# A change to a kernel

A Trainium2 kernel in Tile for eight cores. Each change is traced through the code before it is run; then its result is given, and at the end why.

## The inputs

From the reference program:

~~~python
D_MODEL = 1024
BATCH = 1
SEQ = 512
DEPTH = 1
DEC_BATCH = 1
DEC_SEQ = 512
PAST_LEN = 128
GRID_W = 64
HA = 4
DK_A = 128
DV_A = 128
CONV_K = 5
CHUNK = 64
HB = 8
DH_B = 64
WIN_ROWS = 8
WIN_COLS = 16
N_EXPERTS = 16
EC_FACTOR = 2
D_EXPERT = 2048
RMS_EPS = 1e-6
N_MOD = 6
A_QKV_W = HA * DK_A * 2 + HA * DV_A
A_Z_W = HA * DV_A
A_W = HA * DV_A
B_W = HB * DH_B
IN_WIDTHS = (A_QKV_W, A_Z_W, 2 * HA, 2 * HA, B_W, B_W, B_W, D_MODEL, D_MODEL)
IN_WIDTH = sum(IN_WIDTHS)
kernel_name = "hybrid_deltanet_natten_ec_moe_encoder"
_drawn_inputs = setup_float32
def setup_float32(seed: int = 0) -> dict:
    key = jax.random.key(0)
    ks = jax.random.split(key, 24)
    nrm = lambda k, shp, s: jax.random.normal(k, shp, jnp.float32) * s
    dt = jnp.exp(jax.random.uniform(ks[10], (DEPTH, 2, HA), jnp.float32,
                                    minval=float(np.log(1e-3)), maxval=float(np.log(1e-1))))
    return {
        "x_prompt": nrm(ks[0], (BATCH, SEQ, D_MODEL), 1.0),
        "x_sample": nrm(ks[1], (DEC_BATCH, DEC_SEQ, D_MODEL), 1.0),
        "c_prompt": nrm(ks[2], (BATCH, D_MODEL), 1.0),
        "c_sample": nrm(ks[3], (DEC_BATCH, D_MODEL), 1.0),
        "w_ada": nrm(ks[4], (DEPTH, D_MODEL, N_MOD * D_MODEL), D_MODEL ** -0.5),
        "b_ada": nrm(ks[5], (DEPTH, N_MOD * D_MODEL), 0.02),
        "norm1_g": 1.0 + nrm(ks[6], (DEPTH, D_MODEL), 0.02),
        "w_in": nrm(ks[7], (DEPTH, D_MODEL, IN_WIDTH), D_MODEL ** -0.5),
        "conv_w": nrm(ks[8], (DEPTH, CONV_K, A_QKV_W), CONV_K ** -0.5),
        "a_log": jnp.log(jax.random.uniform(ks[9], (DEPTH, 2, HA), jnp.float32, minval=1.0, maxval=16.0)),
        "dt_bias": dt + jnp.log(-jnp.expm1(-dt)),
        "gn_w": 1.0 + nrm(ks[11], (DEPTH, DV_A), 0.02),
        "rpb": nrm(ks[12], (DEPTH, HB, 2 * WIN_ROWS - 1, 2 * WIN_COLS - 1), 0.02),
        "w_oa": nrm(ks[13], (DEPTH, A_W, D_MODEL), A_W ** -0.5),
        "w_ob": nrm(ks[14], (DEPTH, B_W, D_MODEL), B_W ** -0.5),
        "w_out": nrm(ks[15], (DEPTH, D_MODEL, D_MODEL), D_MODEL ** -0.5),
        "norm2_g": 1.0 + nrm(ks[16], (DEPTH, D_MODEL), 0.02),
        "w_router": nrm(ks[17], (DEPTH, D_MODEL, N_EXPERTS), D_MODEL ** -0.5),
        "w_gate": nrm(ks[18], (DEPTH, N_EXPERTS, D_MODEL, D_EXPERT), D_MODEL ** -0.5),
        "w_up": nrm(ks[19], (DEPTH, N_EXPERTS, D_MODEL, D_EXPERT), D_MODEL ** -0.5),
        "w_down": nrm(ks[20], (DEPTH, N_EXPERTS, D_EXPERT, D_MODEL), D_EXPERT ** -0.5),
        "final_g": 1.0 + nrm(ks[21], (D_MODEL,), 0.02),
    }
def setup_float32(seed=0):
    import zlib
    import numpy as np
    out = dict(_drawn_inputs(seed))
    spreads = {}
    factors = {'norm1_g': 3.298, 'gn_w': 4.468, 'rpb': 7.283, 'norm2_g': 2.814, 'final_g': 2.756}
    for name, (base, spread) in spreads.items():
        noise = np.random.default_rng([zlib.crc32(name.encode()), seed]).standard_normal(out[name].shape)
        drawn = base * np.exp(spread * noise) if base else spread * noise
        out[name] = __import__('jax').numpy.asarray(drawn.astype(out[name].dtype))
    for name, factor in factors.items():
        out[name] = (out[name] * factor).astype(out[name].dtype)
    return out
def setup_inputs():
    return {k: jnp.asarray(v).astype(jnp.bfloat16) for k, v in setup_float32(0).items()}
~~~

## The kernel

This version passes the check below. Parts that the changes do not touch are left out, as marked.

~~~python
import numpy as np
import concourse.bass as bass
from concourse import mybir
F32 = mybir.dt.float32
BF = mybir.dt.bfloat16
F16 = mybir.dt.float16
AF = mybir.ActivationFunctionType
ALU = mybir.AluOpType
AX = mybir.AxisListType.X
RG = [list(range(8))]
EPS = 1e-6
NEG = -1.0e30
def input_shard_spec():
    e8 = ("core_a", "core_b", "hbm")
    h4 = ("core_b", "hbm")
    return {
        "w_ada": (None, None, e8),
        "b_ada": (None, e8),
        "a_log": (None, None, h4),
        "dt_bias": (None, None, h4),
        "rpb": (None, h4, None, None),
        "w_gate": (None, e8, None, None),
# ... lines 23 to 25 left out
def _consts():
# ... lines 27 to 44 left out
    iot = np.tile(i[None, :].astype(np.float64), (n, 1))
# ... lines 46 to 59 left out
        for el in range(2):
            percore[p, 2 * p + el, 8 + el * 128: 8 + (el + 1) * 128] = 1.0
    return c16, clv, c32, percore
def kernel(tc, ins, outs):
    nc = tc.nc
    V, S, T, G, SY = nc.vector, nc.scalar, nc.tensor, nc.gpsimd, nc.sync
# ... lines 66 to 75 left out
    P = es.enter_context(tc.tile_pool(name="P", bufs=1))
    PS = es.enter_context(tc.tile_pool(name="PS", bufs=1, space=bass.MemoryType.PSUM))
    W = es.enter_context(tc.tile_pool(name="W", bufs=1))
    def mm(out, lhsT, rhs, start=True, stop=True, **kw):
        return T.matmul(out, lhsT, rhs, start=start, stop=stop, **kw)
    FR = mybir.dt.float32r
    cnt = [0]
    def ps(shape, tag="mm"):
        cnt[0] += 1
        return PS.tile(shape, F32, name=f"ps{cnt[0]}", tag=tag, bufs={"mm": 4, "nt": 2, "oacc": 1, "sm": 1}[tag])
    def wt(tag="w", dtype=BF, shape=(128, 4096)):
        cnt[0] += 1
        return W.tile(list(shape), dtype, name=f"w{cnt[0]}", tag=tag, bufs=9 if tag == "w" else 1)
    def r4(ap):
        return ap.rearrange("p (t f) -> p t f", t=4)
    def b4(ap):
        return ap.unsqueeze(1).to_broadcast([128, 4, 128])
    def warm(n, tag, dep):
        w_ = ps([128, 512], tag=tag)
        for i in range(n):
            m_ = mm(w_[:], C16[:, 0:128], C16[:, 0:512])
            if i == 0:
                after(m_, dep)
    def after(inst, dep):
        tc.add_manual_dep(inst.ins, dep.ins.name, mybir.DependencyInfo(mybir.DependencyClass.Sync, mybir.DependencyReason.DATA), reason="order")
    def preload(name, dep):
        i_ = S.preload_act_table_set(name)
        after(i_, dep)
        return i_
    PC = P.tile([128, 264], F32, name="PC")
    C16 = P.tile([128, c16n.shape[1]], F16, name="C16")
    C32 = P.tile([128, c32n.shape[1]], F32, name="C32")
    vecA = P.tile([64, 128], BF, name="vecA")
    V.memset(vecA[:], 0.0)
    vecB = P.tile([64, 128], BF, name="vecB")
# ... lines 111 to 117 left out
    def rows(eng, dst, r, nme):
        src = ins[nme]
        n = src.shape[1] // 128
        eng.dma_start(out=dst[r:r + n, :], in_=src[0].rearrange("(k p) -> k p", p=128))
    rows(SY, vecA, 0, "c_prompt")
    rows(S, vecA, 8, "c_sample")
    S.dma_start(out=C16[:], in_=c16d[:])
    for half in range(2):
        for q in range(2):
            SY.dma_start(out=xt[q][:, half * 2:half * 2 + 2, :], in_=xsrc[q][:, half * 2:half * 2 + 2, :])
    for half in range(2):
        SY.dma_start(out=adaw[half], in_=asrc[:, half * 4:half * 4 + 4, :])
    rows(S, vecA, 16, "b_ada")
    S.dma_start(out=PC[:], in_=pcd[bass.ds(pid, 1)].rearrange("o p f -> (o p) f"))
    rows(S, vecB, 0, "norm1_g")
    S.dma_start(out=C32[:], in_=c32d[:])
# ... lines 134 to 138 left out
    BASES = (0, 512, 1024, 1536, 2064, 2576, 3088)
    wA = wt()
    win = {bi: wA[:, bi * 1024:(bi + 1) * 1024].rearrange("p (k n) -> p k n", k=8) for bi in range(4)}
    def loadwin(bi):
        SY.dma_start(out=win[bi], in_=w_in[:, :, bass.ds(BASES[bi] + hd * 128, 128)])
# ... lines 144 to 147 left out
    IOT = C16[:, 384:512]
    J2 = C16[0:62, 512:766].rearrange("p (h y) -> p h y", h=2)
    I32 = C32[:, 0:128]
    ONE32 = C32[:, 128:256]
    U32 = [C32[:, 256:384], C32[:, 384:512]]
    NM = C32[:, 512:576]
    SA, SB, S64 = PC[:, 0:1], PC[:, 1:2], PC[:, 2:3]
    epst = P.tile([128, 4], F32, name="epst")
# ... lines 156 to 159 left out
    MH = P.tile([128, 4], F32, name="MH")
    V.memset(MH[:], -0.5)
    EB, ONEB, LQB, EB4 = epst[:, 0:1], epst[:, 1:2], epst[:, 2:3], epst[:, 3:4]
    def rsqrt(out, in_, scale, tmp, bias2=None, eps=None):
        S.activation(tmp, in_, AF.Ln, bias=EB if eps is None else eps, scale=scale)
        if bias2 is None:
            S.activation(out, tmp, AF.Exp, scale=-0.5)
        else:
            S.activation(out, tmp, AF.Exp, scale=-0.5, bias=bias2)
    Mc = tc.tile_pool(name="M", bufs=1)
    M = Mc.__enter__()
    rpbt = M.tile([15, 2, 31], BF, name="rpbt")
    G.dma_start(out=rpbt[:], in_=ins["rpb"][0].rearrange("h a b -> a h b"))
    adt = M.tile([128, 4], BF, name="adt")
    G.dma_start(out=adt[:, 0:2], in_=ins["a_log"][0].rearrange("d o -> o d").to_broadcast([128, 2]))
    G.dma_start(out=adt[:, 2:4], in_=ins["dt_bias"][0].rearrange("d o -> o d").to_broadcast([128, 2]))
    LVt = M.tile([128, 1792], F16, name="LVt")
    LV = [LVt[:, 0:896].rearrange("p (l f) -> p l f", l=7), LVt[:, 896:1792].rearrange("p (l f) -> p l f", l=7)]
    Ec = tc.tile_pool(name="E", bufs=1)
    E = Ec.__enter__()
    ib = E.tile([128, 3, 128], BF, name="ib")
    V.tensor_copy(out=ib[:, 2, :], in_=I16)
    pv = ps([128, 64])
    mm(pv[:], vecA[:], ib[0:64, 2, 0:64])
    vT = M.tile([128, 64], F32, name="vT")
    V.tensor_copy(out=vT[:], in_=pv[:])
    ba_b = vT[:, 16:22]
    ec = E.tile([128, 16], F32, name="ec")
    S.activation(ec[:], vT[:, 0:16], AF.Tanh, scale=0.5)
    V.scalar_tensor_tensor(out=ec[:], in0=ec[:], scalar=1.0, in1=vT[:, 0:16], op0=ALU.add, op1=ALU.mult)
    sct = E.tile([128, 2, 16], F16, name="sct")
    V.tensor_copy(out=sct[:, 0, :], in_=ec[:])
    V.tensor_tensor(out=sct[:, 1, :], in0=ec[:], in1=sct[:, 0, :], op=ALU.subtract)
# ... lines 193 to 199 left out
    mown = P.tile([128, 6, 2], F32, name="mown")
    mhi = E.tile([128, 6, 2], F32, name="mhi")
    V.tensor_reduce(out=mhi[:], in_=pa[:].rearrange("p j e q -> p j q e"), axis=AX, op=ALU.add)
    V.scalar_tensor_tensor(out=mown[:], in0=mhi[:], scalar=0.5, in1=ba_b.unsqueeze(2).to_broadcast([128, 6, 2]), op0=ALU.mult, op1=ALU.add)
    mall = P.tile([128, 8, 12], F32, name="mall")
    def allgather(dst, src, pat="R p f -> S p R f", kind="repeat"):
        with tc.collective(replica_groups=RG, shared_outs=[dst], sems=1) as cc:
            (recv,) = cc.sems
            inc = cc.remote_dma_broadcast_einops(dst, src, remote_sem=recv, **{kind: pat})
            cc.wait_inc(recv, inc, acquire=[dst])
    allgather(mall[:], mown[:].rearrange("p a b -> p (a b)"))
    def gate(dst, src):
        V.tensor_copy(out=dst, in_=src)
    V.tensor_scalar(out=ib[:, 0, :], in0=I16, scalar1=SA, scalar2=None, op0=ALU.mult)
    V.tensor_scalar(out=ib[:, 1, :], in0=I16, scalar1=SB, scalar2=None, op0=ALU.mult)
    ss = E.tile([128, 8], F32, name="ss")
    junk = E.tile([128, 1024], BF, name="junk", bufs=2)
    t32 = E.tile([128, 8, 512], F32, name="t32")
    rs4 = E.tile([128, 8], F32, name="rs4")
    rt4 = E.tile([128, 4], F32, name="rt4")
    rrow = E.tile([128, 512], F32, name="rrow")
    prs = ps([128, 512], tag="oacc")
    for half in range(2):
        for q in range(2):
            for t in (2 * half, 2 * half + 1):
                if t < 3:
                    S.activation(junk[:], xt[q][:, t, :], AF.Square, accum_out=ss[:, 4 * q + t:4 * q + t + 1])
                else:
                    junkv = E.tile([128, 1024], BF, name="junkv", bufs=2)
# ... lines 229 to 231 left out
        V.tensor_scalar(out=rs4[:, hs], in0=ss[:, hs], scalar1=SA, scalar2=None, op0=ALU.mult)
        V.scalar_tensor_tensor(out=rs4[:, hs], in0=ss[:, 4 + 2 * half:6 + 2 * half], scalar=SB, in1=rs4[:, hs], op0=ALU.mult, op1=ALU.add)
        V.tensor_scalar(out=rt4[:, hs], in0=rs4[:, hs], scalar1=1.0 / 1024, scalar2=EPS, op0=ALU.mult, op1=ALU.add)
# ... lines 235 to 239 left out
        V.tensor_copy(out=rrow[:, half * 256:(half + 1) * 256], in_=prs[:, half * 256:(half + 1) * 256])
    pvb_ = ps([128, 64], tag="sm")
    mm(pvb_[:], vecB[:], ib[0:64, 2, 0:64])
    vB = M.tile([128, 64], F32, name="vB")
    V.tensor_copy(out=vB[:], in_=pvb_[:])
    g1, g2, gnw, cw = vB[:, 0:8], vB[:, 8:16], vB[:, 16:17], vB[:, 17:32]
    mods = mall[:].rearrange("p r (j q) -> p (r j) q", q=2)
    ms = P.tile([128, 48], F32, name="ms")
    V.tensor_scalar(out=ms[:], in0=mods[:, :, 0], scalar1=SA, scalar2=None, op0=ALU.mult)
    V.scalar_tensor_tensor(out=ms[:], in0=mods[:, :, 1], scalar=SB, in1=ms[:], op0=ALU.mult, op1=ALU.add)
    A1 = P.tile([128, 8], F32, name="A1")
    V.scalar_tensor_tensor(out=A1[:], in0=ms[:, 8:16], scalar=1.0, in1=g1, op0=ALU.add, op1=ALU.mult)
    xps = []
    for k in range(8):
        pt = ps([128, 512], tag="mm" if k < 4 or k > 5 else "nt")
# ... lines 255 to 267 left out
    wvb = M.tile([128, 8, 144], BF, name="wvb")
# ... lines 269 to 275 left out
    wr = P.tile([128, 8, 16], BF, name="wr")
    G.tensor_copy(out=wr[0:1, 0, 0:1], in_=mall[0:1, 0, 0:1])
    SY.dma_start(out=wr[:], in_=ins["w_router"][0].rearrange("(k p) n -> p k n", p=128))
    xot = W.tile([128, 4096], BF, name="xot", tag="l0")
# ... lines 280 to 282 left out
    sgtt = W.tile([128, 2048], F32, name="sgt", tag="l1")
    sgt = sgtt[:].rearrange("p (g f) -> p g f", g=16)
    exrt = W.tile([128, 2048], F32, name="exr", tag="l2")
    exrA = exrt[:, 0:1024].rearrange("p (r f) -> p r f", r=8)
    exrBt = P.tile([128, 1024], F32, name="exrB")
    exrs = [exrA, exrBt[:].rearrange("p (r f) -> p r f", r=8)]
    A2 = P.tile([128, 8, 2], F32, name="A2")
    A2o = P.tile([128, 8], F32, name="A2o")
    HP = [hT[:].rearrange("p (k f) -> p k f", k=8), hL[:].rearrange("p (k f) -> p k f", k=8)]
# ... lines 292 to 304 left out
    NEGM = []
    for d in range(2):
        t_ = M.tile([128, 128], F32, name=f"ng{d}")
        V.tensor_scalar(out=t_[:], in0=U32[d], scalar1=1.0, scalar2=-NEG, op0=ALU.subtract, op1=ALU.mult)
        NEGM.append(t_)
    U16 = [U16f]
    U16b = M.tile([128, 128], F16, name="U16b")
    V.tensor_copy(out=U16b[:], in_=U32[1])
    U16.append(U16b[:])
    IN16 = M.tile([128, 128], F16, name="IN16")
    V.tensor_scalar(out=IN16[:], in0=I16, scalar1=-1.0, scalar2=None, op0=ALU.mult)
    ONEr = M.tile([128, 128], FR, name="ONEr")
    V.tensor_copy(out=ONEr[:], in_=ONE32)
    NOD = M.tile([128, 128], F32, name="NOD")
    V.tensor_scalar(out=NOD[:], in0=I32, scalar1=-1.0, scalar2=1.0, op0=ALU.mult, op1=ALU.add)
    gnh = M.tile([128, 1], F32, name="gnh")
    after(V.tensor_scalar(out=gnh[:], in0=gnw, scalar1=0.5, scalar2=None, op0=ALU.mult), lastmod)
    vTg2 = P.tile([128, 8], F32, name="vTg2")
    after(V.tensor_copy(out=vTg2[:], in_=g2), lastmod)
    dtb = M.tile([128, 2], F32, name="dtb")
    after(V.tensor_copy(out=dtb[:], in_=adt[:, 2:4]), lastmod)
    nea = M.tile([128, 2], F32, name="nea")
    after(S.activation(nea[:], adt[:, 0:2], AF.Exp), lastmod)
    rpT = M.tile([62, 15], BF, name="rpT")
    pr = ps([62, 15], tag="sm")
    mm(pr[:], rpbt[:].rearrange("a h b -> a (h b)"), ib[0:15, 2, 0:15])
    after(V.tensor_copy(out=rpT[:], in_=pr[:]), lastmod)
    TB = M.tile([128, 15, 64], BF, name="TB")
# ... lines 333 to 351 left out
    ch = []
    def chunk(gsrc=None):
        c = len(ch)
        tg = order[c]
        t_ = W2.tile([128, 4096], BF, name=f"v{c}", tag="v", bufs=4) if tg == "v" else wt(tg)
        el, j = c // 12, c % 12
        if j < 8:
            v_ = t_[:].rearrange("p (k n) -> p k n", k=8)
            src = (wg_src if j % 2 == 0 else wu_src)[el][:, :, (j // 2) * 512:(j // 2 + 1) * 512]
        else:
            v_ = t_[:].rearrange("p (k n) -> p k n", k=4)
            src = wd_src[el][:, (j - 8) * 4:(j - 7) * 4, :]
        if gsrc is not None:
            G.tensor_copy(out=t_[0:1, 0:1], in_=gsrc)
        SY.dma_start(out=v_, in_=src)
        ch.append(v_)
    for _ in range(3):
        chunk()
    hown = M.tile([128, 2, 8, 128], F16, name="hown")
    Ec.__exit__(None, None, None)
    Dc = tc.tile_pool(name="D", bufs=1)
    D = Dc.__enter__()
    def dt(name, shape=(128, 512), dtype=F32, tag=None, bufs=1):
        cnt[0] += 1
        return D.tile(list(shape), dtype, name=f"{name}_{cnt[0]}", tag=tag or name, bufs=bufs)
    def proj(bi, tag="mm"):
        p_ = ps([128, 512], tag=tag)
        for k in range(8):
            for e in range(2):
                mm(p_[:], win[bi][:, k, :], HP[e][:, k, :], start=k == 0 and e == 0, stop=k == 7 and e == 1)
        return p_
    tanhs = []
    def conv(bi, p_):
        a = dt("pc", bufs=2)
        V.tensor_scalar(out=a[:], in0=p_[:], scalar1=cw[:, bi * 5 + 2:bi * 5 + 3], scalar2=None, op0=ALU.mult)
        for s_ in (-2, -1, 1, 2):
            lo, hi = max(0, -s_), 512 - max(0, s_)
            V.scalar_tensor_tensor(out=a[:, lo:hi], in0=p_[:, lo + s_:hi + s_], scalar=cw[:, bi * 5 + 2 + s_:bi * 5 + 3 + s_],
                                   in1=a[:, lo:hi], op0=ALU.mult, op1=ALU.add)
        th = dt("th", bufs=2)
        tanhs.append(S.activation(th[:], a[:], AF.Tanh, scale=0.5))
        y = dt(f"y{bi}")
        V.scalar_tensor_tensor(out=y[:], in0=th[:], scalar=1.0, in1=a[:], op0=ALU.add, op1=ALU.mult)
        return y
# ... lines 396 to 416 left out
    V.scalar_tensor_tensor(out=zs[:], in0=thz[:], scalar=1.0, in1=pz[:], op0=ALU.add, op1=ALU.mult)
# ... lines 418 to 422 left out
        V.tensor_copy(out=ba16[:, :, 2 * j:2 * j + 2].rearrange("p c t -> p t c"), in_=pvbs[j][:, :, 128:144])
# ... lines 424 to 426 left out
        V.tensor_copy(out=bt[:, d, :], in_=ba16[:, bass.ds(hd + 4 * d, 1), :].rearrange("p o t -> p (o t)"))
        V.tensor_scalar(out=al[:, d, :], in0=ba16[:, bass.ds(hd + 8 + 4 * d, 1), :].rearrange("p o t -> p (o t)"),
                        scalar1=dtb[:, d:d + 1], scalar2=None, op0=ALU.add)
    beta = dt("beta", (128, 2, 4))
    tb_ = S.activation(beta[:], bt[:], AF.Tanh, scale=0.5)
    V.tensor_scalar(out=beta[:], in0=beta[:], scalar1=0.5, scalar2=0.5, op0=ALU.mult, op1=ALU.add)
# ... lines 433 to 435 left out
    for half in range(2):
# ... lines 437 to 443 left out
    def natten():
        pq = proj(4, "nt")
        q32 = dt("pe", bufs=2)
        V.tensor_scalar(out=q32[:], in0=pq[:], scalar1=0.125, scalar2=None, op0=ALU.mult)
# ... lines 448 to 455 left out
        S.copy(out=kb[:, 0, :], in_=pk_[:])
        V.tensor_tensor(out=kb[:, 1, :], in0=pk_[:], in1=kb[:, 0, :], op=ALU.subtract)
        yield
        yield
        exB = M.tile([128, 8, 128], F32, name="exB")
        prev = None
        PTq = {}
        def tail(i, pe, dg):
            ptp = ps([128, 4, 128], "nt")
            for t in range(4):
                T.transpose(ptp[:, t, :], pe[:, t * 128:(t + 1) * 128], I32)
            if i % 2 == 0:
                PTq[i // 2] = dt("PT", (128, 4, 2, 128))
            (V.tensor_copy if i % 2 else S.copy)(out=PTq[i // 2][:, :, i % 2, :], in_=ptp[:])
# ... lines 470 to 500 left out
    def gates():
        for g4 in range(4):
            pg = ps([128, 4, 128], "oacc")
            for f in range(4):
                for k in range(8):
                    for e in range(2):
                        mm(pg[:, f, :], wgt[g4][:, k, f * 128:(f + 1) * 128], hown[:, e, k, :], start=k == 0 and e == 0, stop=k == 7 and e == 1)
                if f % 2 == 1 and f < 3:
                    yield
            S.copy(out=sgt[:, g4 * 4:(g4 + 1) * 4, :], in_=pg[:])
            yield
    def xresid():
        ibs = dt("ibs", (128, 2, 128), BF)
        V.tensor_scalar(out=ibs[:, 0, :], in0=I16, scalar1=SA, scalar2=None, op0=ALU.mult)
        V.tensor_scalar(out=ibs[:, 1, :], in0=I16, scalar1=SB, scalar2=None, op0=ALU.mult)
        for half in range(2):
            p_ = ps([128, 4, 128], "nt")
            for f in range(4):
                for q in range(2):
                    k = half * 4 + f
                    mm(p_[:, f, :], xot[:, q * 1024 + k * 128:q * 1024 + (k + 1) * 128], ibs[:, q, :], start=q == 0, stop=q == 1)
            S.copy(out=xown[:, half * 512:(half + 1) * 512], in_=p_[:].rearrange("p a b -> p (a b)"))
            yield
    def fillers():
        yield from natten()
        yield from xresid()
    fill = fillers()
    gfill = gates()
    def fl(n=1):
        for _ in range(0):
            next(fill, None)
# ... lines 532 to 541 left out
        V.tensor_tensor(out=ys[bi][:], in0=ys[bi][:], in1=rn[:], op=ALU.mult)
# ... lines 543 to 545 left out
    after(S.activation(aa[:], al[:], AF.Abs), pl6)
    S.activation(aa[:], aa[:], AF.Exp, scale=-1.0)
    S.activation(aa[:], aa[:], AF.Ln, bias=ONEB)
    V.scalar_tensor_tensor(out=aa[:], in0=al[:], scalar=0.0, in1=aa[:], op0=ALU.max, op1=ALU.add)
    gg = dt("gg", (128, 2, 4))
    for d in range(2):
        V.tensor_scalar(out=gg[:, d, :], in0=aa[:, d, :], scalar1=nea[:, d:d + 1], scalar2=-1.0, op0=ALU.mult, op1=ALU.mult)
    gh = dt("gh", (128, 2, 2, 4), F16)
    V.tensor_copy(out=gh[:, 0], in_=gg[:])
    V.tensor_tensor(out=gh[:, 1], in0=gg[:], in1=gh[:, 0], op=ALU.subtract)
    pgc = ps([128, 2, 8], tag="sm")
    for d in range(2):
        mm(pgc[:, d, 0:4], U32[d], gg[:, d, :])
        mm(pgc[:, d, 4:8], ONE32, gg[:, d, :])
    gc = dt("gc", (128, 2, 8))
    V.tensor_copy(out=gc[:], in_=pgc[:])
# ... lines 562 to 564 left out
    V.tensor_tensor(out=kpc[:], in0=gc[:, :, 4:8], in1=gc[:, :, 0:4], op=ALU.subtract)
# ... lines 566 to 568 left out
    V.tensor_scalar(out=beg[:], in0=beg[:], scalar1=-1.0, scalar2=None, op0=ALU.mult)
# ... lines 570 to 577 left out
    V.tensor_tensor(out=r4(kk[:]), in0=pkk[:], in1=b4(NOD[:]), op=ALU.mult)
    S.copy(out=qk[:], in_=pqk[:].rearrange("p t f -> p (t f)"))
    fl()
    qg, qkd, M16, A32, dds = [], [], [], [], []
    def late(d):
        dd, em = dds[d]
        G.tensor_tensor(out=dd[:], in0=qk[:], in1=dd[:], op=ALU.mult)
        qkd.append(dd)
        G.tensor_tensor(out=em[:], in0=qn[:], in1=em[:], op=ALU.mult)
        qg.append(em)
        G.tensor_tensor(out=r4(A32[d][:]), in0=r4(A32[d][:]), in1=b4(I32), op=ALU.add)
    for d in range(2):
        prb = ps([128, 512])
        for t in range(4):
            for e in range(2):
                mm(prb[:, t * 128:(t + 1) * 128], gh[:, e, d, t:t + 1].to_broadcast([128, 128]), U16[d], start=e == 0, stop=e == 1)
        dd = dt("ed", bufs=4)
        for t in range(4):
# ... lines 596 to 601 left out
        for t in range(4):
            sl = slice(t * 128, (t + 1) * 128)
            V.scalar_tensor_tensor(out=m32[:, sl], in0=kk[:, sl], scalar=beta[:, d, t:t + 1], in1=dd[:, sl], op0=ALU.mult, op1=ALU.mult)
        m_ = dt(f"M{d}", dtype=F16)
        S.copy(out=m_[:], in_=m32[:])
# ... lines 607 to 610 left out
    def level(d, lv):
        cm = dt(f"cm{d}", dtype=F16, bufs=2)
        (G if lv > 2 else V).tensor_tensor(out=r4(cm[:]), in0=r4(M16[d][:]), in1=b4(LV[d][:, lv, :]), op=ALU.mult)
        return cm
    X, XT = [None, None], [None, None]
    I4 = b4(I16)
    for d in range(2):
        pw = ps([128, 512])
        cm = level(d, 0)
        for t in range(4):
            sl = slice(t * 128, (t + 1) * 128)
            mm(pw[:, sl], cm[:, sl], I16)
        x_ = dt(f"X{d}", dtype=F16, bufs=2)
        xt_ = dt(f"XT{d}", dtype=F16, bufs=2)
        V.tensor_tensor(out=r4(x_[:]), in0=I4, in1=r4(cm[:]), op=ALU.subtract)
        V.tensor_tensor(out=r4(xt_[:]), in0=I4, in1=r4(pw[:]), op=ALU.subtract)
# ... lines 627 to 629 left out
    def tokens():
        for nme, src in (("k", kn), ("v", yv)):
            p_ = ps([128, 4, 128])
            for t in range(4):
                T.transpose(p_[:, t, :], src[:, t * 128:(t + 1) * 128], I32)
            for d in range(2):
                if nme == "k":
                    for lst, cf, tg in ((kpr, kpc, "kpr"), (kbg, beg, "kbg")):
                        a = dt(f"{tg}{d}", (128, 4, 128), tag={"kpr0": "kk", "kbg0": "qk", "kpr1": "y0"}.get(f"{tg}{d}"))
                        V.tensor_tensor(out=a[:], in0=p_[:], in1=cf[:, d, :].unsqueeze(2).to_broadcast([128, 4, 128]), op=ALU.mult)
                        lst.append(a)
                elif d == 0:
# ... lines 642 to 646 left out
    for lv in range(1, 7):
        ws = []
        for d in range(2):
            pw = ps([128, 512])
            cm = level(d, lv)
            for t in range(4):
                sl = slice(t * 128, (t + 1) * 128)
                mm(pw[:, sl], cm[:, sl], XT[d][:, sl])
            w_ = dt(f"W{d}", dtype=F16)
# ... lines 656 to 658 left out
        for d in range(2):
            w_ = ws[d]
            pz_ = ps([128, 512])
            for t in range(4):
                sl = slice(t * 128, (t + 1) * 128)
                mm(pz_[:, sl], w_[:, sl], X[d][:, sl])
            xn_ = dt(f"X{d}", dtype=F16, bufs=2)
            V.tensor_tensor(out=xn_[:], in0=X[d][:], in1=pz_[:], op=ALU.subtract)
            py = ps([128, 512])
            for t in range(4):
                sl = slice(t * 128, (t + 1) * 128)
                mm(py[:, sl], X[d][:, sl], w_[:, sl], start=True, stop=d == 0)
                if d:
                    mm(py[:, sl], IN16[:], XT[d][:, sl], start=False, stop=True)
            xtn = dt(f"XT{d}", dtype=F16, bufs=2) if lv < 6 else dt("pc", bufs=2)
            if d:
                S.mul(out=xtn[:], in_=py[:], mul=-1.0)
            else:
                V.tensor_tensor(out=xtn[:], in0=XT[d][:], in1=py[:], op=ALU.subtract)
            XT[d] = xtn
            X[d] = xn_
# ... lines 680 to 685 left out
    for d in range(2):
        pr_ = ps([128, 512])
        for t in range(4):
            sl = slice(t * 128, (t + 1) * 128)
            mm(pr_[:, sl], A32[d][:, sl], XT[d][:, sl])
        rt = dt(f"M{d}", dtype=F16)
        V.tensor_tensor(out=r4(rt[:]), in0=I4, in1=r4(pr_[:]), op=ALU.subtract)
        prs_.append(rt)
    fl()
    for d in range(2):
        px_ = ps([128, 512])
        for t in range(4):
            sl = slice(t * 128, (t + 1) * 128)
            mm(px_[:, sl], XT[d][:, sl], I32, start=True, stop=False)
            mm(px_[:, sl], prs_[d][:, sl], X[d][:, sl], start=False, stop=True)
        x1_ = dt("th", bufs=2)
        S.copy(out=x1_[:], in_=px_[:])
# ... lines 703 to 705 left out
    for d in range(2):
        pw = ps([128, 512])
        for t in range(4):
            sl = slice(t * 128, (t + 1) * 128)
            mm(pw[:, sl], kbg[d][:, t, :], X[d][:, sl])
        w_ = dt("sr", bufs=2)
# ... lines 712 to 715 left out
    g1c = P.tile([128, 8], F32, name="g1c")
    V.tensor_scalar(out=g1c[:], in0=ms[:, 16:24], scalar1=0.5, scalar2=None, op0=ALU.mult)
    for q in range(2):
        V.scalar_tensor_tensor(out=A2[:, :, q], in0=mods[:, 32:40, q], scalar=1.0, in1=vTg2[:], op0=ALU.add, op1=ALU.mult)
    V.scalar_tensor_tensor(out=A2o[:], in0=ms[:, 32:40], scalar=1.0, in1=vTg2[:], op0=ALU.add, op1=ALU.mult)
    wr32 = P.tile([128, 8, 16], F32, name="wr32")
    wrA = P.tile([128, 8, 16], F32, name="wrA")
    after(V.tensor_copy(out=wr32[:], in_=wr[:]), pl6)
    V.tensor_tensor(out=wrA[:], in0=wr32[:], in1=A2o[:].unsqueeze(2).to_broadcast([128, 8, 16]), op=ALU.mult)
    plc = ps([128, 16], tag="sm")
    for k in range(8):
        mm(plc[:], ms[:, 24 + k:25 + k].to_broadcast([128, 128]), wr32[:, k, :], start=k == 0, stop=k == 7)
    lgc = P.tile([128, 16], F32, name="lgc")
    V.tensor_copy(out=lgc[:], in_=plc[:])
# ... lines 730 to 733 left out
    def omm(c, lhsT, rhs):
        seen[0] = seen.get(0, 0) + 1
        mm(po[:, c * 128:(c + 1) * 128], lhsT, rhs, start=seen[0] == 1, stop=seen[0] == 14, skip_group_check=True)
    for step in range(4):
        vns = []
        for d in range(2):
            c = step if d == 0 else 3 - step
            sl = slice(c * 128, (c + 1) * 128)
            pv_ = smt[:, d, :]
            mm(pv_, X[d][:, sl], vb[d][:, c, :], start=True, stop=step == 0)
# ... lines 744 to 753 left out
        for d in range(2):
            c = step if d == 0 else 3 - step
            sl = slice(c * 128, (c + 1) * 128)
            if step < 3:
                pd = smt[:, 2 + d, :]
                mm(pd, kpr[d][:, c, :], vns[d][:])
                sn = dt(f"S32{d}", (128, 128), bufs=2)
                if step == 0:
                    V.tensor_copy(out=sn[:], in_=pd)
                else:
                    V.scalar_tensor_tensor(out=sn[:], in0=S32[d][:], scalar=dec[:, d, c:c + 1], in1=pd, op0=ALU.mult, op1=ALU.add)
                S32[d] = sn
            omm(c, vns[d][:], qkd[d][:, sl])
# ... lines 767 to 785 left out
    P2c = tc.tile_pool(name="P2", bufs=1)
    P2 = P2c.__enter__()
    W2c = tc.tile_pool(name="W2", bufs=1)
    W2 = W2c.__enter__()
    fg = P2.tile([128, 1024], BF, name="fg")
    S.dma_start(out=fg[:], in_=ins["final_g"].rearrange("(o f) -> o f", o=1).to_broadcast([128, 1024]))
    Fc = tc.tile_pool(name="F", bufs=1)
    F = Fc.__enter__()
    while len(ch) < 9:
        chunk(gsrc=exrA[0:1, 0, 0:1])
    while len(ch) < 12:
        chunk()
    after(S.activation(sgt[:, 8:16, :], sgt[:, 8:16, :], AF.Tanh, scale=0.5), exAcp)
    after(S.activation(sgt[:, 0:8, :], sgt[:, 0:8, :], AF.Tanh, scale=0.5), exAcp)
    oab = P.tile([128, 2, 2, 4, 128], F16, name="oab")
    def take(br):
        src = exrs[br][:, bass.ds(sq_ * 4, 4), :]
        V.tensor_copy(out=oab[:, 0, br], in_=src)
        return V.tensor_tensor(out=oab[:, 1, br], in0=src, in1=oab[:, 0, br], op=ALU.subtract)
    def outproj(br, half):
        p_ = ps([128, 4, 128], tag="mm")
        for f in range(4):
            fc = half * 4 + f
            for h_ in range(4):
                for e in range(2):
                    mm(p_[:, f, :], wo[br][:, h_, fc * 128:(fc + 1) * 128], oab[:, e, br, h_, :], start=h_ == 0 and e == 0, stop=h_ == 3 and e == 1)
        return p_
    take(1)
# ... lines 814 to 816 left out
    for half in range(2):
        p_ = pB[half]
        t_ = F.tile([128, 4, 128], F32, name=f"tB{half}")
        tbi = V.scalar_tensor_tensor(out=t_[:], in0=sgt[:, 8 + half * 4:12 + half * 4, :], scalar=1.0, in1=p_[:], op0=ALU.add, op1=ALU.mult)
        after(tbi, take0)
        tB.append(t_)
    grow = []
    def growrow():
        off = 40
        gr = P2.tile([128, 1024], F32, name="grow1")
        for half in range(2):
            pgr = ps([128, 512], tag="nt")
            for f in range(4):
                dgm = O.tile([128, 128], F32, name="dgm", bufs=2)
                V.tensor_scalar(out=dgm[:], in0=I32, scalar1=ms[:, off + half * 4 + f:off + half * 4 + f + 1], scalar2=None, op0=ALU.mult)
                mm(pgr[:, f * 128:(f + 1) * 128], ONE32, dgm[:])
            S.copy(out=gr[:, half * 512:(half + 1) * 512], in_=pgr[:])
        grow.append(gr)
    pmsg = P.tile([128, 144], F32, name="pmsg")
    V.memset(pmsg[:], 0.0)
    mT = F.tile([128, 2, 8, 128], F16, name="mT")
    for half in range(2):
        p_ = outproj(0, half)
        hs = slice(half * 4, half * 4 + 4)
        t1 = F.tile([128, 4, 128], F32, name="t1", bufs=2)
        V.scalar_tensor_tensor(out=t1[:], in0=sgt[:, hs, :], scalar=1.0, in1=p_[:], op0=ALU.add, op1=ALU.mult)
        V.tensor_tensor(out=t1[:], in0=t1[:], in1=tB[half][:], op=ALU.add)
        S.copy(out=mT[:, 0, hs, :], in_=t1[:])
        V.tensor_tensor(out=mT[:, 1, hs, :], in0=t1[:], in1=mT[:, 0, hs, :], op=ALU.subtract)
    x1 = P2.tile([128, 1024], F32, name="x1")
    st = P.tile([128, 12], F32, name="st")
    xn2 = P2.tile([128, 1024], F16, name="xn2")
    x1T = F.tile([128, 8, 128], F32, name="x1T")
    xoT = xown.rearrange("p (k t) -> p k t", k=8)
    pm = [ps([128, 4, 128], tag="nt") for _ in range(2)]
    for kh in range(2):
        for n in range(2):
            for f in range(4):
                for k in range(kh * 4, kh * 4 + 4):
                    for e in range(2):
                        mm(pm[n][:, f, :], wout[k // 4][:, k % 4, (n * 4 + f) * 128:(n * 4 + f + 1) * 128], mT[:, e, k, :],
                           start=kh == 0 and f == 0 and k == 0 and e == 0, stop=kh == 1 and f == 3 and k == 7 and e == 1, skip_group_check=True)
    pss_ = ps([128, 1], tag="oacc")
    for n in range(2):
        for f in range(4):
            k = n * 4 + f
            V.scalar_tensor_tensor(out=x1T[:, k, :], in0=pm[n][:, f, :], scalar=g1c[:, k:k + 1], in1=xoT[:, k, :], op0=ALU.mult, op1=ALU.add)
        sqx = F.tile([128, 4, 128], F32, name="sqx", bufs=2)
        S.activation(sqx[:], x1T[:, n * 4:n * 4 + 4, :], AF.Square)
        for f in range(4):
            mm(pss_[:], sqx[:, f, :], ONE32[:, 0:1], start=n == 0 and f == 0, stop=n == 1 and f == 3)
    V.tensor_scalar(out=st[:, 2:3], in0=pss_[:], scalar1=1.0 / 1024, scalar2=EPS, op0=ALU.mult, op1=ALU.add)
    G.tensor_tensor(out=st[:, 3:4], in0=st[:, 2:3], in1=MH[:, 0:1], op=ALU.pow)
    pl = ps([128, 16], tag="sm")
    for k in range(8):
        plm = mm(pl[:], x1T[:, k, :], wrA[:, k, :], start=k == 0, stop=k == 7)
    lg = F.tile([128, 16], F32, name="lg")
    V.scalar_tensor_tensor(out=lg[:], in0=pl[:], scalar=st[:, 3:4], in1=lgc[:], op0=ALU.mult, op1=ALU.add)
    pr_ = pmsg[:, 0:16]
    V.tensor_reduce(out=st[:, 5:6], in_=lg[:], axis=AX, op=ALU.max, negate=True)
    S.activation(pr_, lg[:], AF.Exp, bias=st[:, 5:6], accum_out=st[:, 6:7])
    V.reciprocal(out=st[:, 6:7], in_=st[:, 6:7])
    V.tensor_scalar(out=pr_, in0=pr_, scalar1=st[:, 6:7], scalar2=None, op0=ALU.mult)
    ppt = ps([16, 128], tag="sm")
    T.transpose(ppt[:], pr_, I32)
    S.copy(out=pmsg[0:16, 16:144], in_=ppt[:])
    for n in range(2):
        pT = ps([128, 4, 128])
        for f in range(4):
            T.transpose(pT[:, f, :], x1T[:, n * 4 + f, :], I32)
        sl = slice(n * 512, (n + 1) * 512)
        S.activation(xn2[:, sl], pT[:].rearrange("p a b -> p (a b)"), AF.Copy, scale=st[:, 3:4])
        V.tensor_copy(out=x1[:, sl], in_=pT[:].rearrange("p a b -> p (a b)"))
    Fc.__exit__(None, None, None)
    Oc = tc.tile_pool(name="O", bufs=1)
    O = Oc.__enter__()
    pall = O.tile([128, 8, 144], F32, name="pall", tag="pl", bufs=1)
    allgather(pall[:], pmsg[:])
    xall = O.tile([128, 8, 1024], F16, name="xall")
    allgather(xall[:], xn2[:])
    growrow()
    warm(14, "oacc", plm)
    pcol = O.tile([128, 8, 2], F32, name="pcol")
    V.tensor_copy(out=pcol[:], in_=pall[:, :, bass.ds(pid * 2, 2)])
    while len(ch) < 16:
        chunk(gsrc=pall[0:1, 0, 0:1])
    ncol = O.tile([128, 8, 2], F32, name="ncol")
    V.tensor_scalar(out=ncol[:], in0=pcol[:], scalar1=-1.0, scalar2=None, op0=ALU.mult)
    rank = O.tile([128, 8, 2], F32, name="rank")
    for q in range(2):
        for el in range(2):
            pb = ps([128, 512])
            pbm = mm(pb[:], PC[0:16, 8 + el * 128:8 + (el + 1) * 128], pall[0:16, q * 4:(q + 1) * 4, 16:144])
            for t in range(4):
                j = q * 4 + t
                if el == 0:
                    jk = O.tile([128, 512], BF, name="jk")
                    V.tensor_scalar(out=jk[:], in0=pb[:], scalar1=pcol[:, j, el:el + 1], scalar2=None,
                                    op0=ALU.is_gt, op1=ALU.add, accum_out=rank[:, j, el:el + 1])
                else:
                    jka = O.tile([128, 512], BF, name="jka")
                    lastsign = S.activation(jka[:], pb[:], AF.Sign, bias=ncol[:, j, el:el + 1], accum_out=rank[:, j, el:el + 1])
    warm(16, "oacc", pbm)
    mk = O.tile([128, 2, 4, 2], F16, name="mk")
    mkv = mk[:].rearrange("p q t e -> p (q t) e")
    V.tensor_scalar(out=mkv[:, :, 0], in0=rank[:, :, 0], scalar1=64.0, scalar2=None, op0=ALU.is_lt)
    V.tensor_scalar(out=mkv[:, :, 1], in0=rank[:, :, 1], scalar1=-384.0, scalar2=None, op0=ALU.is_lt)
    preload("silu_and_others", lastsign)
    pcs = ps([128, 2, 4, 2], tag="sm")
# ... lines 926 to 928 left out
    slot = P.tile([128, 16], F32, name="slot")
# ... lines 930 to 932 left out
    OH = O.tile([128, 16, 64], F16, name="OH")
    for q in range(2):
        V.tensor_tensor(out=OH[:, q * 8:q * 8 + 8, :], in0=IOT[:, 0:64].unsqueeze(1).to_broadcast([128, 8, 64]),
                        in1=slot[:, q * 8:q * 8 + 8].unsqueeze(2).to_broadcast([128, 8, 64]), op=ALU.is_equal)
    xe = O.tile([128, 8, 2, 2, 64], F16, name="xe")
    for k in range(8):
        px = ps([128, 2, 2, 64])
        for q in range(2):
            for t in range(4):
                j = (q * 4 + t) * 2
                mm(px[:, q, :, :], xall[:, q * 4 + t, k * 128:(k + 1) * 128], OH[:, j:j + 2, :], start=t == 0, stop=t == 3)
        V.tensor_scalar(out=xe[:, k, :, 0, :], in0=px[:, 0, :, :], scalar1=A2[:, k, 0:1], scalar2=mods[:, 24 + k, 0:1],
                        op0=ALU.mult, op1=ALU.add)
        S.activation(xe[:, k, :, 1, :], px[:, 1, :, :], AF.Identity, bias=mods[:, 24 + k, 1:2], scale=A2[:, k, 1:2])
    sall = P.tile([128, 8, 16], F32, name="sall")
    allgather(sall[:], slot[:])
    ph = O.tile([128, 16, 2], F16, name="ph")
# ... lines 950 to 952 left out
    pgw = ps([128, 2, 2], tag="sm")
    for el in range(2):
        for q in range(2):
            for t in range(4):
                j = (q * 4 + t) * 2 + el
                mm(pgw[q * 64:(q + 1) * 64, el, :], OH[:, j, :], ph[:, j, :], start=t == 0, stop=t == 3)
    gw2 = P.tile([128, 2, 2], F32, name="gw2")
    V.tensor_copy(out=gw2[:], in_=pgw[:])
    gw = P.tile([128, 2], F32, name="gw")
    V.tensor_tensor(out=gw[:], in0=gw2[:, :, 0], in1=gw2[:, :, 1], op=ALU.add)
    cb = O.tile([128, 16, 128], F16, name="cb")
    def onehots():
        so = O.tile([128, 8, 2], F32, name="so")
        V.tensor_scalar(out=so[:], in0=sall[:, :, bass.ds(pid * 2, 2)], scalar1=S64, scalar2=None, op0=ALU.add)
        for g4 in range(4):
            pt = ps([128, 4, 128], tag="nt")
            for f in range(4):
                j = g4 * 4 + f
                oc = O.tile([128, 128], F16, name="oc", bufs=3)
                V.tensor_scalar(out=oc[:], in0=IOT, scalar1=so[:].rearrange("p r e -> p (r e)")[:, j:j + 1], scalar2=None, op0=ALU.is_equal)
                mm(pt[:, f, :], oc[:], I16)
            V.tensor_copy(out=cb[:, g4 * 4:(g4 + 1) * 4, :], in_=pt[:])
            yield
    oh = onehots()
    yall0 = []
    py = [None, None]
    def combine(el, n, src, start, stop):
        for r_ in range(8):
            mm(py[n][:], cb[:, r_ * 2 + el, :], src[:, r_, :], start=start and r_ == 0, stop=stop and r_ == 7)
    for el in range(2):
        heT = O.tile([128, 16, 128], F16, name="heT")
        for f4 in range(4):
            wgx, wux = ch[el * 12 + f4 * 2], ch[el * 12 + f4 * 2 + 1]
            pg = ps([128, 4, 128])
            pu = ps([128, 4, 128])
            for pt_, wx in ((pg, wgx), (pu, wux)):
                for f in range(4):
                    for k in range(8):
                        mm(pt_[:, f, :], wx[:, k, f * 128:(f + 1) * 128], xe[:, k, el, :, :].rearrange("p q n -> p (q n)"), start=k == 0, stop=k == 7)
            sg_ = O.tile([128, 4, 128], F32, name="sgm", bufs=2)
            S.activation(sg_[:], pg[:], AF.Silu)
            V.tensor_tensor(out=heT[:, f4 * 4:f4 * 4 + 4, :], in0=pu[:], in1=sg_[:], op=ALU.mult)
            for _ in range(2):
                if len(ch) < 24:
                    chunk()
            if el == 1:
                next(oh, None)
        ye = [O.tile([128, 512], F16, name=f"ye{el}_{n}") for n in range(2)]
        if el == 0:
            pd = [ps([128, 512], tag="nt") for _ in range(2)]
            for f in range(16):
                for n in range(2):
                    mm(pd[n][:], heT[:, f, :], ch[8 + f // 4][:, f % 4, n * 512:(n + 1) * 512], start=f == 0, stop=f == 15)
            for n in range(2):
                V.tensor_scalar(out=ye[n][:], in0=pd[n][:], scalar1=gw[:, el:el + 1], scalar2=None, op0=ALU.mult)
                yt = W2.tile([128, 8, 512], F16, name="yt0", tag="v", bufs=4) if n == 0 else W.tile([128, 8, 512], F16, name="yt1", tag="l0")
                yall0.append(yt)
                allgather(yt[:], ye[n][:])
        else:
            py = [ps([128, 512], tag="oacc"), ps([128, 512], tag="sm")]
            for n in range(2):
                pd_ = ps([128, 512], tag="nt")
                for f in range(16):
                    mm(pd_[:], heT[:, f, :], ch[20 + f // 4][:, f % 4, n * 512:(n + 1) * 512], start=f == 0, stop=f == 15)
                V.tensor_scalar(out=ye[n][:], in0=pd_[:], scalar1=gw[:, el:el + 1], scalar2=None, op0=ALU.mult)
                allgather(xall[:, :, n * 512:(n + 1) * 512], ye[n][:])
                combine(0, n, yall0[n], True, False)
    x2 = O.tile([128, 1024], F32, name="x2", tag="pl", bufs=1)
    for n in range(2):
        sl = slice(n * 512, (n + 1) * 512)
        combine(1, n, xall[:, :, sl], False, True)
        V.tensor_tensor(out=x2[:, sl], in0=py[n][:], in1=grow[0][:, sl], op=ALU.mult)
        V.tensor_tensor(out=x2[:, sl], in0=x2[:, sl], in1=x1[:, sl], op=ALU.add)
        jk3 = O.tile([128, 512], BF, name="jk3")
        S.activation(jk3[:], x2[:, sl], AF.Square, accum_out=st[:, 7 + n:8 + n])
    V.tensor_tensor(out=st[:, 9:10], in0=st[:, 7:8], in1=st[:, 8:9], op=ALU.add)
    V.tensor_scalar(out=st[:, 11:12], in0=st[:, 9:10], scalar1=1.0 / 1024, scalar2=EPS, op0=ALU.mult, op1=ALU.add)
    G.tensor_tensor(out=st[:, 10:11], in0=st[:, 11:12], in1=MH[:, 0:1], op=ALU.pow)
    fo = O.tile([128, 1024], BF, name="fo")
    fall = xall[:].bitcast(BF)
    for n in range(2):
        sl = slice(n * 512, (n + 1) * 512)
        V.scalar_tensor_tensor(out=fo[:, sl], in0=x2[:, sl], scalar=st[:, 10:11], in1=fg[:, sl], op0=ALU.mult, op1=ALU.mult)
    allgather(fall, fo[:])
    for q in range(2):
        for t in range(4):
            (SY if t % 2 == 0 else S).dma_start(out=outs[q][0, t * 128:(t + 1) * 128, :], in_=fall[:, q * 4 + t, :])
    Oc.__exit__(None, None, None)
    W2c.__exit__(None, None, None)
# ... lines 1042 to 1044 left out
~~~

## The check

Each version is built for the chip and then run in the instruction-level simulator with its race detector on. The run must end, and the outputs must be finite and agree with the reference within bounds. A version can fail by a data race, a semaphore race, a deadlock, NaN or inf, wrong values, a read of memory that it has not written, or a refusal by the build. The simulator fills memory that was never written with NaN and refuses most reads of bytes that still belong to an earlier tile. Tile gives a tile its slot at its first write; tiles of one tag take their slots in the order in which the code first writes them, while other ready work may be reordered; a deadlock over slots is found when the kernel is built.

## Change 1, to the kernel above

~~~diff
--- before.py
+++ after.py
@@ -793,7 +793,7 @@
     F = Fc.__enter__()
     while len(ch) < 9:
         chunk(gsrc=exrA[0:1, 0, 0:1])
-    while len(ch) < 12:
+    while len(ch) < 10:
         chunk()
     after(S.activation(sgt[:, 8:16, :], sgt[:, 8:16, :], AF.Tanh, scale=0.5), exAcp)
     after(S.activation(sgt[:, 0:8, :], sgt[:, 0:8, :], AF.Tanh, scale=0.5), exAcp)
@@ -822,14 +822,11 @@
         tB.append(t_)
     grow = []
     def growrow():
-        off = 40
         gr = P2.tile([128, 1024], F32, name="grow1")
         for half in range(2):
             pgr = ps([128, 512], tag="nt")
             for f in range(4):
-                dgm = O.tile([128, 128], F32, name="dgm", bufs=2)
-                V.tensor_scalar(out=dgm[:], in0=I32, scalar1=ms[:, off + half * 4 + f:off + half * 4 + f + 1], scalar2=None, op0=ALU.mult)
-                mm(pgr[:, f * 128:(f + 1) * 128], ONE32, dgm[:])
+                mm(pgr[:, f * 128:(f + 1) * 128], mods[:, 40 + half * 4 + f, :].unsqueeze(2).to_broadcast([128, 2, 64]), I32)
             S.copy(out=gr[:, half * 512:(half + 1) * 512], in_=pgr[:])
         grow.append(gr)
     pmsg = P.tile([128, 144], F32, name="pmsg")
@@ -864,12 +861,14 @@
         sqx = F.tile([128, 4, 128], F32, name="sqx", bufs=2)
         S.activation(sqx[:], x1T[:, n * 4:n * 4 + 4, :], AF.Square)
         for f in range(4):
-            mm(pss_[:], sqx[:, f, :], ONE32[:, 0:1], start=n == 0 and f == 0, stop=n == 1 and f == 3)
+            pssm = mm(pss_[:], sqx[:, f, :], ONE32[:, 0:1], start=n == 0 and f == 0, stop=n == 1 and f == 3)
     V.tensor_scalar(out=st[:, 2:3], in0=pss_[:], scalar1=1.0 / 1024, scalar2=EPS, op0=ALU.mult, op1=ALU.add)
     G.tensor_tensor(out=st[:, 3:4], in0=st[:, 2:3], in1=MH[:, 0:1], op=ALU.pow)
     pl = ps([128, 16], tag="sm")
     for k in range(8):
         plm = mm(pl[:], x1T[:, k, :], wrA[:, k, :], start=k == 0, stop=k == 7)
+        if k == 4:
+            after(plm, pssm)
     lg = F.tile([128, 16], F32, name="lg")
     V.scalar_tensor_tensor(out=lg[:], in0=pl[:], scalar=st[:, 3:4], in1=lgc[:], op0=ALU.mult, op1=ALU.add)
     pr_ = pmsg[:, 0:16]
@@ -878,15 +877,23 @@
     V.reciprocal(out=st[:, 6:7], in_=st[:, 6:7])
     V.tensor_scalar(out=pr_, in0=pr_, scalar1=st[:, 6:7], scalar2=None, op0=ALU.mult)
     ppt = ps([16, 128], tag="sm")
-    T.transpose(ppt[:], pr_, I32)
+    pptm = T.transpose(ppt[:], pr_, I32)
     S.copy(out=pmsg[0:16, 16:144], in_=ppt[:])
     for n in range(2):
         pT = ps([128, 4, 128])
         for f in range(4):
-            T.transpose(pT[:, f, :], x1T[:, n * 4 + f, :], I32)
+            tm_ = T.transpose(pT[:, f, :], x1T[:, n * 4 + f, :], I32)
+            if f == 0:
+                after(tm_, plm)
         sl = slice(n * 512, (n + 1) * 512)
         S.activation(xn2[:, sl], pT[:].rearrange("p a b -> p (a b)"), AF.Copy, scale=st[:, 3:4])
         V.tensor_copy(out=x1[:, sl], in_=pT[:].rearrange("p a b -> p (a b)"))
+    if "DBG" in globals():
+        DBG(tc, "dbg_x1", x1[:])
+        DBG(tc, "dbg_p", pmsg[:])
+        DBG(tc, "dbg_mT", mT[:])
+        DBG(tc, "dbg_oab", exrA)
+        DBG(tc, "dbg_ms", ms[:])
     Fc.__exit__(None, None, None)
     Oc = tc.tile_pool(name="O", bufs=1)
     O = Oc.__enter__()
@@ -895,7 +902,7 @@
     xall = O.tile([128, 8, 1024], F16, name="xall")
     allgather(xall[:], xn2[:])
     growrow()
-    warm(14, "oacc", plm)
+    warm(10, "oacc", pptm)
     pcol = O.tile([128, 8, 2], F32, name="pcol")
     V.tensor_copy(out=pcol[:], in_=pall[:, :, bass.ds(pid * 2, 2)])
     while len(ch) < 16:
@@ -916,7 +923,7 @@
                 else:
                     jka = O.tile([128, 512], BF, name="jka")
                     lastsign = S.activation(jka[:], pb[:], AF.Sign, bias=ncol[:, j, el:el + 1], accum_out=rank[:, j, el:el + 1])
-    warm(16, "oacc", pbm)
+    warm(9, "oacc", pbm)
     mk = O.tile([128, 2, 4, 2], F16, name="mk")
     mkv = mk[:].rearrange("p q t e -> p (q t) e")
     V.tensor_scalar(out=mkv[:, :, 0], in0=rank[:, :, 0], scalar1=64.0, scalar2=None, op0=ALU.is_lt)
@@ -1004,7 +1011,7 @@
                 for n in range(2):
                     mm(pd[n][:], heT[:, f, :], ch[8 + f // 4][:, f % 4, n * 512:(n + 1) * 512], start=f == 0, stop=f == 15)
             for n in range(2):
-                V.tensor_scalar(out=ye[n][:], in0=pd[n][:], scalar1=gw[:, el:el + 1], scalar2=None, op0=ALU.mult)
+                V.scalar_tensor_tensor(out=ye[n][:], in0=pd[n][:], scalar=gw[:, el:el + 1], in1=grow[0][:, n * 512:(n + 1) * 512], op0=ALU.mult, op1=ALU.mult)
                 yt = W2.tile([128, 8, 512], F16, name="yt0", tag="v", bufs=4) if n == 0 else W.tile([128, 8, 512], F16, name="yt1", tag="l0")
                 yall0.append(yt)
                 allgather(yt[:], ye[n][:])
@@ -1014,25 +1021,25 @@
                 pd_ = ps([128, 512], tag="nt")
                 for f in range(16):
                     mm(pd_[:], heT[:, f, :], ch[20 + f // 4][:, f % 4, n * 512:(n + 1) * 512], start=f == 0, stop=f == 15)
-                V.tensor_scalar(out=ye[n][:], in0=pd_[:], scalar1=gw[:, el:el + 1], scalar2=None, op0=ALU.mult)
+                V.scalar_tensor_tensor(out=ye[n][:], in0=pd_[:], scalar=gw[:, el:el + 1], in1=grow[0][:, n * 512:(n + 1) * 512], op0=ALU.mult, op1=ALU.mult)
                 allgather(xall[:, :, n * 512:(n + 1) * 512], ye[n][:])
                 combine(0, n, yall0[n], True, False)
     x2 = O.tile([128, 1024], F32, name="x2", tag="pl", bufs=1)
     for n in range(2):
         sl = slice(n * 512, (n + 1) * 512)
         combine(1, n, xall[:, :, sl], False, True)
-        V.tensor_tensor(out=x2[:, sl], in0=py[n][:], in1=grow[0][:, sl], op=ALU.mult)
-        V.tensor_tensor(out=x2[:, sl], in0=x2[:, sl], in1=x1[:, sl], op=ALU.add)
+        V.tensor_tensor(out=x2[:, sl], in0=py[n][:], in1=x1[:, sl], op=ALU.add)
         jk3 = O.tile([128, 512], BF, name="jk3")
         S.activation(jk3[:], x2[:, sl], AF.Square, accum_out=st[:, 7 + n:8 + n])
-    V.tensor_tensor(out=st[:, 9:10], in0=st[:, 7:8], in1=st[:, 8:9], op=ALU.add)
-    V.tensor_scalar(out=st[:, 11:12], in0=st[:, 9:10], scalar1=1.0 / 1024, scalar2=EPS, op0=ALU.mult, op1=ALU.add)
+        if n == 0:
+            V.tensor_scalar(out=st[:, 9:10], in0=st[:, 7:8], scalar1=1.0 / 1024, scalar2=EPS, op0=ALU.mult, op1=ALU.add)
+        V.tensor_tensor(out=x2[:, sl], in0=x2[:, sl], in1=fg[:, sl], op=ALU.mult)
+    V.scalar_tensor_tensor(out=st[:, 11:12], in0=st[:, 8:9], scalar=1.0 / 1024, in1=st[:, 9:10], op0=ALU.mult, op1=ALU.add)
     G.tensor_tensor(out=st[:, 10:11], in0=st[:, 11:12], in1=MH[:, 0:1], op=ALU.pow)
     fo = O.tile([128, 1024], BF, name="fo")
     fall = xall[:].bitcast(BF)
-    for n in range(2):
-        sl = slice(n * 512, (n + 1) * 512)
-        V.scalar_tensor_tensor(out=fo[:, sl], in0=x2[:, sl], scalar=st[:, 10:11], in1=fg[:, sl], op0=ALU.mult, op1=ALU.mult)
+    S.activation(fo[:, 0:512], x2[:, 0:512], AF.Copy, scale=st[:, 10:11])
+    V.tensor_scalar(out=fo[:, 512:1024], in0=x2[:, 512:1024], scalar1=st[:, 10:11], scalar2=None, op0=ALU.mult)
     allgather(fall, fo[:])
     for q in range(2):
         for t in range(4):
~~~

### Trace

1. The hunks, in order.
- a. The second `while len(ch)` bound drops from 12 to 10: weight chunks 10 and 11 (tags from `order`) are issued later.
- b. `growrow`: `dgm` and its VectorE op go; the matmul takes a broadcast view of `mods` as stationary and `I32` as moving, into `pgr` (tag "nt").
- c. Manual edges: `pl` matmul k=4 after the last `pss_` matmul; first transpose of each `pT` after `plm`; names `pssm`, `pptm`.
- d. A `DBG` block under `if "DBG" in globals()`.
- e. `warm` counts 14→10 and 16→9 (tag "oacc"); the first now depends on `pptm`.
- f. Both `ye[n]` writes become `scalar_tensor_tensor` with `grow[0]` as `in1`.
- g. Tail: the `grow` multiply leaves `x2`, `fg` is multiplied into `x2` in place, `st[:, 9:12]` is rebuilt, `fo` is written half by ScalarE, half by VectorE.

2. Hunk a. Does every chunk exist before its use? `while len(ch) < 16: chunk(gsrc=pall[0:1, 0, 0:1])` now creates chunks 10 to 15. The expert loop adds two per `f4` trip: 18 after el=0,f4=0, 24 after f4=3. The el=0 down projection reads `ch[8..11]`, all created by then. Chunks 10 and 11 now get a gate copy into `t_[0:1, 0:1]` before a DMA that covers the tile; Tile orders that write-after-write pair.

3. Can the slots deadlock? `c = len(ch)` and `tg = order[c]` are unchanged, and no other printed tile of tag "w" or "v" is created between the old and new positions, so the first-write order per tag is the same. The chunks now also depend on `pall`, which comes from `pmsg`, and `pmsg` reads no expert chunk. The definition of `order` is in omitted lines. A later issue closes no slot cycle here, since nothing that `pall` needs waits for chunk 10 or 11.

4. Hunk b, values. `mods` is `mall` viewed `p (r j) q`, shape [128, 48, 2] fp32. `mods[:, 40+4*half+f, :]` is [128, 2]; unsqueezed and broadcast it is [128, 2, 64], 128 stationary columns, m = q*64 + n. The matmul computes `lhsT.T @ rhs`: out[m, c] = Σp mods[p, idx, m//64]·I[p, c] = mods[c, idx, m//64]. First trip: idx 40, `pgr[:, 0:128]`. Middle, half=0,f=3: idx 43, columns 384:512. Last: idx 47, `gr[:, 896:1024]`. So gr[m, k*128+c] is gate feature k*128+c of sequence q = m//64. The old code gave ms[c, 40+k] on every row: the same feature mapping, for the core's own sequence.

5. Do the rows of `ye` use that same q split? `pd[n]` rows are the columns of `heT[:, f, :]`, which are the moving columns `xe[:, k, el, :, :].rearrange("p q n -> p (q n)")`: row = q*64 + slot. `pgw[q * 64:(q + 1) * 64, el, :]` uses the same rows for `gw`. Rows 0–63 are sequence 0 and rows 64–127 sequence 1, matching `gr`.

6. Is moving the gate before the combine exact? `py[n]` = Σ `cb.T @ ye` over r and el. `cb` is the transpose of `oc = (IOT == so)`, with `so = sall + S64`. A token selects rows so[token]; `slot` is matched against `IOT[:, 0:64]`, so a chosen slot is below 64, and S64 shifts it by the core's sequence. The values of S64 and the `slot` lines are omitted. An unchosen token must match no row, and a chosen one must hit its own sequence's half, for the old sum to have been the expert output of that token; `cb` is untouched. The gate depends only on feature and sequence, so scaling each row by its sequence's gate equals scaling the combined token. `mall` is gathered to all cores, so the expert's core holds both sequences' gates. The algebra holds.

7. Is the stationary operand legal? It is SBUF fp32, dim 0 steps partitions 0–127, later dims are [1, 2] and [0, 64] element steps inside the row. Both operands are fp32 with K=128. The kernel already feeds a zero-step fp32 stationary in `mm(plc[:], ms[:, 24 + k:25 + k].to_broadcast([128, 128]), wr32[:, k, :])`, and a moving operand with two free dims in `OH[:, j:j + 2, :]`. New is a stationary with two free dims that do not merge. The Trainium skill, page "SBUF — State Buffer", says later dims are element steps along the partition and lists TensorE's stationary operand with a later step among measured cases; on a zero step in a third dim the Trainium skill does not say. This stays a residual risk, not a shown refusal.

8. PSUM bits in `pgr`: four matmuls, each start and stop true, into disjoint 128-column ranges of one bank. A start clears bits, not data, and nothing accumulates, so `S.copy` reads 512 written columns.

9. Hunk c. `after(plm, pssm)` at k=4: `pssm` is the n=1,f=3 matmul, written earlier and independent of `pl`. `plm` after the loop is k=7. The `pT` transposes wait on it; `pl` needs `x1T`, `wrA` and the "sm" slot, none fed by `pT` (tag "mm"). All edges point backwards in program order, TensorE to TensorE, the form `warm` uses. No cycle forms. `pl` and `pss_` are separate tiles, hence separate banks.

10. Hunks d, e. No printed line defines `DBG`; the guard skips the block unless an omitted line does. The warm tile takes the single "oacc" slot after `pss_` is released by the `st[:, 2:3]` op; `pptm` lies downstream of that op, so the wait is satisfiable. Counts affect timing only.

11. Hunk f, operands. `in0` is the only PSUM tensor; scalar `gw[:, el]` and `in1` `grow[0]` are SBUF, all from partition 0. `gr` lives in P2 and is fully written in `growrow()` before the expert loop. Output fp16: pd·gw·gate, with gw a probability and the gate of order one to a few, far below 65504. One fp16 rounding remains, of the same relative size.

12. Hunk g. n=0: x2 = py + x1; Square accumulates into `st[:, 7:8]`; `st[:, 9:10]` = s0/1024 + EPS; then `x2 *= fg`. Could the multiply overtake the ScalarE read? It is a write after read on `x2[:, 0:512]`, which Tile orders. n=1 fills `st[:, 8:9]`. `st[:, 11:12]` = s1/1024 + st9 = mean square + EPS. Both inputs there are `st` at partition 0. `st[:, 10:11]` is its power −0.5. `fo` = x2·fg·rstd over 0:512 and 512:1024, both written before `allgather(fall, fo[:])`. Copy with a pointer scale is the form used for `xn2`; here source and bf16 destination are SBUF, both open to ScalarE.

13. Space shrinks: `dgm` is gone and no tile is added.

14. Weighing. No certain fault appears: no slot cycle, no unwritten read, same mathematics. The riskiest new access is the [128, 2, 64] broadcast stationary in `growrow`; its row split is closed by `"p q n -> p (q n)"` on `xe`, and only a possible build refusal of that pattern remains. The version is expected to pass.

Verdict before the run: it passes the check (chance of passing: 82 in 100).

### Result

The version was refused by the build.

~~~text
AssertionError: matmul: the stationary operand (lhsT) lowers to [[96, 128], [1, 2], [0, 64]], which must be a [K, M] pattern with exactly one free dimension (got 3 dims including the partition dim); slice or rearrange lhsT so its free dims merge (the compiler back end: "RHS AP can only have one free dimension")
~~~

## Trying a fix

Step 7 of the trace reached this operand and left it as a residual risk; its three dims are the fault. In the message `[96, 128]` is the partition dim of `mods`, `[1, 2]` the sequence and `[0, 64]` the broadcast; the last two cannot merge. A repair needs one free dim per stationary operand: one matmul per sequence.

~~~diff
--- before.py
+++ after.py
@@ -827,5 +827,6 @@
             pgr = ps([128, 512], tag="nt")
             for f in range(4):
-                mm(pgr[:, f * 128:(f + 1) * 128], mods[:, 40 + half * 4 + f, :].unsqueeze(2).to_broadcast([128, 2, 64]), I32)
+                for q in range(2):
+                    mm(pgr[q * 64:(q + 1) * 64, f * 128:(f + 1) * 128], mods[:, 40 + half * 4 + f, q:q + 1].to_broadcast([128, 64]), I32)
             S.copy(out=gr[:, half * 512:(half + 1) * 512], in_=pgr[:])
         grow.append(gr)
~~~

Each stationary operand becomes a [128, 1] column broadcast to 64, one free dim, the form `plc` already uses. Rows q*64 to q*64+63 get the gate of sequence q, and all 128 rows are written before `S.copy`. Output at partition 64 follows `pgw`, whose operands are fp16. Nothing accumulates in `pgr`, and no tile is added. The refusal may still hide a later fault in the moved chunks or the tail. Chance of passing: 85 in 100.

The patched version passed the check.

The run confirms that one-free-dim stationaries build and that output rows 64 to 127 from fp32 operands pass the check; the patched version was not run on a chip. The patch cures the fault. It keeps the per-sequence gate rows and the removal of `dgm`, and gives up only the count of matmuls, eight per `pgr` instead of four. The printed code shows no second place to mend; no run tested the other hunks alone.

## Why change 1 failed

The rule comes from the message: the stationary operand must be a [K, M] pattern with exactly one free dimension after merging. Two free dims of count above 1 merge only where the outer step equals the inner step times the inner count; under a zero-step inner dim that product is 0, while the sequence dim steps by 1. Before the change `growrow` used `ONE32` as stationary, a dense slice with one free dim, and `dgm` was the moving operand.

On a chip. The build refuses this version, so no program exists and nothing reaches a chip.

The trace in hindsight. Step 7 reached the operand and described it exactly: "New is a stationary with two free dims that do not merge." It then closed with "This stays a residual risk, not a shown refusal", and step 14 ranked it under a pass. The only multi-dim precedent cited from the kernel, `OH[:, j:j + 2, :]`, is a moving operand, and even that one is a contiguous slice whose dims merge into 128 elements, so it was no example of unmerged dims. The printed code pointed the other way: stationaries are cut to one free dim (`OH[:, j, :]`, `cm[:, sl]`, `heT[:, f, :]`), and `rpbt[:].rearrange("a h b -> a (h b)")` merges two free dims just before use as `lhsT`. The layout arithmetic of steps 4 to 6 agrees with the patched version, which passed.

To carry over. When a change gives a matmul a new `lhsT` view, write out its [step, count] pairs and confirm that exactly one free dimension is left after merging. A zero-step broadcast placed inside a dim of count above 1 and nonzero step does not merge, and what a moving operand accepts proves nothing for the stationary.
